# A change to a kernel

A Trainium2 kernel in raw Bass. Each change is traced through the code before it is run; then its result is given, and at the end why.

## The inputs

From the reference program:

~~~python
D_MODEL = 1024
BATCH = 1
SEQ = 512
DEPTH = 2
HEAD_DIM = 64
MIX_WIDTH = D_MODEL
A_HEADS = 4
DIFF_QK_DIM = HEAD_DIM // 2
DIFF_V_DIM = HEAD_DIM
B_HEADS = 6
C_HEADS = 6
DILATED_PATTERNS = ((128, 1), (512, 4), (2048, 16))
Q_BLOCK = 128
ROPE_THETA = 10000.0
D_FF = 2816
CONV_WIDTH = 3
NORM_EPS = 1e-6
SUBLN_EPS = 1e-5
FORGET_BIAS_INIT = 4.0
A_Q = A_HEADS * 2 * DIFF_QK_DIM
A_K = A_HEADS * 2 * DIFF_QK_DIM
A_V = A_HEADS * DIFF_V_DIM
B_W = B_HEADS * HEAD_DIM
C_W = C_HEADS * HEAD_DIM
IN_COLS = A_Q + A_K + A_V + 3 * B_W + 3 * C_W + C_HEADS
DEPTH_2 = 1
CHUNK = 64
N_MEM = 256
D_MIX = D_MODEL
D_RNN = D_MIX // 2
D_ATT = D_MIX - D_RNN
N_RNN_BLOCKS = 8
RNN_BLOCK = D_RNN // N_RNN_BLOCKS
CONV_WIDTH_2 = 4
RG_LRU_C = 8.0
N_ATT_HEADS = 8
ATT_HEAD_DIM = D_ATT // N_ATT_HEADS
LEFT_CHUNKS = 8
BAND = (LEFT_CHUNKS + 1) * CHUNK
REL_CLIP = 128
N_XHEADS = 4
XHEAD_DIM = D_MODEL // N_XHEADS
N_GROUPS = 4
EXPERTS_PER_GROUP = 8
N_EXPERTS = N_GROUPS * EXPERTS_PER_GROUP
def setup_inputs(seed=0):
    out = dict(first_inputs(seed))
    for name, value in second_inputs(seed + 1).items():
        if name != "x":
            out[name + "_2"] = value
    return out
def setup_inputs(seed=0):
    import zlib
    import numpy as np
    out = dict(_drawn_inputs(seed))
    spreads = {}
    factors = {'g_attn': 3.802,
     'subln_g': 3.404,
     'g_mlp': 3.593,
     'conv_b': 3.867,
     'rnn_ba_2': 8.0,
     'rnn_bx_2': 4.858,
     'gn_att_w_2': 3.18,
     'ln2_w_2': 8.0,
     'mem_norm_w_2': 8.0,
     'router_group_b_2': 64.0,
     'router_expert_b_2': 38.352,
     'final_norm_w_2': 7.772,
     'ln3_w_2': 8.0}
    for name, (base, spread) in spreads.items():
        noise = np.random.default_rng([zlib.crc32(name.encode()), seed]).standard_normal(out[name].shape)
        drawn = base * np.exp(spread * noise) if base else spread * noise
        out[name] = jnp.asarray(drawn.astype(out[name].dtype))
    for name, factor in factors.items():
        out[name] = (out[name] * factor).astype(out[name].dtype)
    return out
~~~

## The kernel

This version passes the check below. Parts that the changes do not touch are left out, as marked.

~~~python
import math
from contextlib import ExitStack
import numpy as np
import concourse.bass as bass
from concourse import mybir
P = 128
T = 512
NT = T // P
D = 1024
KD = D // P
DEPTH = 2
HD = 64
A_HEADS, B_HEADS, C_HEADS = 4, 6, 6
HEADS = A_HEADS + B_HEADS + C_HEADS
PAIRS = HEADS // 2
# ... lines 16 to 19 left out
QUARTER = 256
RING = 5
NEG = -1.0e30
NORM_EPS, SUBLN_EPS, EPS2 = 1e-6, 1e-5, 1e-6
D_RNN = 512
CT = D_RNN // P
W_CONV2 = 4
HEADS2 = 8
XHEADS, XDIM = 4, 256
NMEM = 256
# ... lines 30 to 34 left out
SUB = 64
# ... lines 36 to 40 left out
SPARE = {q: n for n, q in enumerate(q for q in range(TURNS) if TURN[q] is None)}
COLUMN = [EXPERTS + len(SPARE) * (b // TURNS) + SPARE[b % TURNS] if TURN[b % TURNS] is None else 8 * (b // TURNS) + TURN[b % TURNS] for b in range(BLOCKS)]
IN_SLOTS, OUT_SLOTS, UP_SLOTS, DOWN_SLOTS = 12, 4, FH, (FH + 1) // 2
SLOTS = IN_SLOTS + OUT_SLOTS + 2 * (UP_SLOTS + DOWN_SLOTS)
assert SLOTS == 50 and SLOTS % RING == 0
HALVES = [2] * (IN_SLOTS + OUT_SLOTS) + ([2] * (UP_SLOTS + DOWN_SLOTS - 1) + [0]) * 2
CUM = [sum(HALVES[:i]) for i in range(SLOTS + 1)]
# ... lines 48 to 53 stand in the diff
MOD_BLOCKS = 6 * D // MOD_COLS
MOD_CHUNKS = MOD_BLOCKS * KD
# ... lines 56 to 76 left out
E_LN1, E_CW, E_CB, E_BA, E_BX, E_LAM, E_GR, E_GA, E_LN2, E_MEM, E_LN3, E_FIN = 0, 8, 24, 28, 32, 36, 40, 44, 48, 56, 64, 72
# ... lines 78 to 80 left out
K_ID, K_ON, K_OD, K_OR, K_BO, K_RA, K_RB, K_TRI = (6 * T + P * i for i in range(8))
K_SEL = K_TRI + P
# ... lines 83 to 102 left out
def tiles_before(jobs):
    return [sum(1 if job[0] == "A" else 2 for job in jobs[:i]) for i in range(len(jobs) + 1)]
JOBS = jobs_of_layer()
# ... lines 106 to 108 left out
UNITS = 2 * len(JOBS)
PTILES = tiles_before(JOBS)[-1]
JOBS2 = [("D", pair, 2 * pair, qb) for pair in range(HEADS2 // 2) for qb in range(NT)]
# ... lines 112 to 119 left out
PIECE = KD * QUARTER // 2
CH_ATT = sum(3 if job[0] == "A" else 1 for job in JOBS)
CH_LAYER = 4 + CH_NORM + CH_ROPE * len(ROPE) + N_LOGSIG + CH_ATT + CH_MLP * FT
def build(nc, a):
    with ExitStack() as ctx:
        def sb(name, shape, dt=F32):
            return ctx.enter_context(nc.sbuf_tensor(name, shape, dt))
        def sem(name):
            return ctx.enter_context(nc.semaphore(name))
        shared = {"hT": [P, KD, T], "arena": [P, 26624], "S": [P, NS, T], "tmp": [P, 6 * T], "kc": [P, NK]}
        with ExitStack() as twins:
            hT_r, arena_r, S_r, tmp_r, kc_r = [twins.enter_context(nc.sbuf_tensor(n + "_r", shape, F32R)) for n, shape in shared.items()]
        hT, arena, S, tmp, kc = [sb(n, shape) for n, shape in shared.items()]
# ... lines 133 to 141 left out
        h_lo = arena_r[:, 22528:26624].rearrange("p (k t) -> p k t", k=KD)
# ... lines 143 to 148 left out
        onesR, blk64 = kc[:, K_OR:K_OR + P], kc[:, K_BO:K_BO + P]
        toep = sb("toep", [P, 2, T])
        sq = tmp[:, 0:2 * T].rearrange("p (b t) -> p b t", b=2)
        hn = tmp[:, 2 * T:4 * T].rearrange("p (b t) -> p b t", b=2)
        raw, t1 = sq, hn
        rot = tmp[:, 4 * T:6 * T].rearrange("p (b t) -> p b t", b=2)
# ... lines 155 to 159 left out
        std = sb("std", [P, T])
        rs = sb("rs", [P, T])
        pcall = sb("pcall", [P, DEPTH, NCOL])
        pc = sb("pc", [P, NCOL])
        pc2 = sb("pc2", [P, NPRM2 + 16])
# ... lines 165 to 174 left out
        epsc = sb("epsc", [P, 3])
# ... lines 176 to 194 left out
        blkM = sb("blkM", [P, EXPERTS], I32)
        psum = ctx.enter_context(nc.psum_tensor("bank", [P, 8, 512], F32))
# ... lines 197 to 203 stand in the diff
        xr = S
        xc = qk[:, 0:CT, :]
        r_gate = [hn[:, 0, :], hn[:, 1, :], rot[:, 0, :], rot[:, 1, :]]
        i_gate = [S[:, c, :] for c in range(CT)]
        h_rec = [gpad[:, 0, 0:T], gpad[:, 1, 0:T]]
        xq = qk[:, 0:8, :]
        xk = big[:, 8 * T:12 * T].rearrange("p (k m) -> p k m", k=KD)
# ... lines 211 to 216 stand in the diff
        row_ids, block_ids = kc[:, K_RA:K_RA + P], kc[:, K_RB:K_RB + BLOCKS]
        ering = arena[:, 0:24576].rearrange("p (r c) -> p r c", r=6)
# ... lines 219 to 223 left out
        xtok = [S[:, 2 * t:2 * t + 2, :].rearrange("p a t -> p (a t)") if t < 2 else tmp[:, 2 * T + (t - 2) * D:2 * T + (t - 1) * D] for t in range(NT)]
# ... lines 225 to 281 left out
                eng.wait_ge(s["tiles_done"], tiles(l, CUM[i + 1]))
            else:
                eng.wait_ge(s["down_done"], l * 2 * KD + (2 * KD + (KD if i < SLOTS - 1 else 2 * KD)))
        def w_slot(memory, i, piece):
            at = (i % RING) * 2 * PIECE + piece * PIECE
            return memory[:, at:at + PIECE]
        def proj_lo(memory, i, piece):
            at = (i % PROJ_RING) * 2 * PIECE + piece * PIECE
            return memory[:, at:at + PIECE]
        def proj_hi(i, piece):
            at = (PROJ_RING + i % 2) * 2 * PIECE + piece * PIECE
# ... lines 293 to 297 left out
        def pieces2(i):
            return pieces(DEPTH, 0) + 2 * i
        def next_layer(l):
            return nc.s_assert_within(l + 1, 1, DEPTH - 1, skip_runtime_bounds_check_because="the branch is taken for l < DEPTH - 1 only")
        def tiles(l, n):
            return l * TILES + TILES + n
        block = ctx.enter_context(nc.Block())
        @block.sync
        def _(sp):
# ... lines 307 to 335 left out
                    sp.wait_ge(s["tiles_done"], base(TILES, CUM[j + 1]))
                else:
                    sp.wait_ge(s["down_done"], base(2 * KD, KD if j < SLOTS - 1 else 2 * KD))
            def load(p, dst, src):
                n, w = dst.shape[1:]
                for h in range(2):
                    at = (slice(0, P), slice(h * n // 2, (h + 1) * n // 2)) if n > 1 else (slice(0, P), slice(0, 1), slice(h * w // 2, (h + 1) * w // 2))
# ... lines 343 to 386 left out
                        sp.wait_ge(s["tiles_done"], tiles(l, 2))
# ... lines 388 to 411 left out
            for m, w in enumerate(("rnn_wa_2", "rnn_wx_2")):
# ... lines 413 to 416 left out
            sp.dma_start(gcol[:, :], a["ln3_cols"]).then_inc(s["router_in"], 16)
            sp.dma_start(rb[:, :], bass.AP(a["router_b"].tensor, 0, [[0, P], [1, NR]])).then_inc(s["router_in"], 16)
# ... lines 419 to 425 stand in the diff
                        slot_free(DEPTH, i)
                    else:
                        sp.wait_ge(s["tiles_done"], tiles(DEPTH, 2 * (i - PROJ_RING) + 2))
                    load(i % PROJ_RING, wring[:, i % PROJ_RING, :, :], w[:, :, c * QUARTER:(c + 1) * QUARTER])
# ... lines 430 to 460 left out
            sp.wait_ge(s["tiles_done"], tiles(DEPTH, 2 * SLOTS2))
# ... lines 462 to 483 left out
        def _(pe):
            mm = nc.tensor.matmul
            pe.sem_inc(s["tiles_done"], TILES)
# ... lines 487 to 500 left out
            def keep_busy(b, n, width=T):
                for _ in range(n):
                    mm(b[:, 0:width], onesD, one6[:, 0:width], start=True, stop=True)
# ... lines 504 to 535 left out
            def proj_mm(b, i, k, j, lo, start, stop):
                at = (k % 4) * QUARTER + j * P
# ... lines 538 to 553 left out
                            ins.then_inc(s["tiles_done"], 1)
            def proj_token(b, i, j, lo, between=None):
                for t in range(2):
# ... lines 557 to 559 left out
                    for k in range(KD):
                        at = (k % 4) * QUARTER
# ... lines 562 to 569 left out
            def mem_feature(b, i, j):
                for k in range(KD):
                    at = (k % 4) * QUARTER + j * P
                    w_h, w_l = proj_hi(i, k // 4)[:, at:at + P], proj_lo(arena_r, i, k // 4)[:, at:at + P]
                    mm(b[:, 0:NMEM], w_h, mem_part(mem_hi, k), start=k == 0, stop=False)
                    mm(b[:, 0:NMEM], w_h, mem_part(mem_lo, k), start=False, stop=False)
                    ins = mm(b[:, 0:NMEM], w_l, mem_part(mem_hi, k), start=False, stop=k == KD - 1)
                return ins
            def mem_token(b, i, t):
                for k in range(KD):
                    at = (k % 4) * QUARTER
                    w_h, w_l = proj_hi(i, k // 4)[:, at:at + QUARTER], proj_lo(arena_r, i, k // 4)[:, at:at + QUARTER]
                    x_h, x_l = mem_part(mem_hi, k, t * P, t * P + P), mem_part(mem_lo, k, t * P, t * P + P)
                    mm(b[:, 0:QUARTER], x_h, w_h, start=k == 0, stop=False)
                    mm(b[:, 0:QUARTER], x_l, w_h, start=False, stop=False)
                    ins = mm(b[:, 0:QUARTER], x_h, w_l, start=False, stop=k == KD - 1)
                return ins
            def normed_lo(k):
# ... lines 588 to 599 left out
            def attention(jobs, U, N, J, Q, scores, lows=None, copied=None, beside=None):
                n = len(jobs)
                tile0 = tiles_before(jobs)
                for j in range(n + LAG + 1):
                    if j < n:
                        if j >= 2:
                            pe.wait_ge(s["max_ready"], U + 2 * (j - 1))
                        scores(jobs[j], [bank[(2 * j + m) % NS] for m in range(2)])
                    if beside is not None:
                        beside(j)
                    if LAG <= j < n + LAG:
                        jj = j - LAG
                        if jj == 0 and copied is not None:
                            pe.wait_ge(s["o_copied"], copied)
                        for tile in range(tile0[jj], tile0[jj + 1]):
                            u = 2 * jj + tile - tile0[jj]
                            pe.wait_ge(s["p_ready"], N + (tile + 1))
                            if tile >= 2:
                                pe.wait_ge(s["pt_ready"], N + (tile - 1))
                            for kb in range(jobs[jj][3] + 1):
                                ins = nc.tensor.transpose(bank[4 + tile % 2][:, kb * P:(kb + 1) * P], probs(u)[:, kb * P:(kb + 1) * P], ident)
                            ins.then_inc(s["t_done"], 1)
                    if j >= LAG + 1:
                        jj = j - LAG - 1
                        _, _, g, qb = jobs[jj]
                        pe.wait_ge(s["pt_ready"], N + tile0[jj + 1])
                        if qb == 0 and g >= 4:
                            pe.wait_ge(s["o_copied"], Q + (g // 2 - 1))
                            if lows is not None and g >= 8:
                                pe.wait_ge(s["o_low"], lows + (g // 2 - 3))
                        for kb in range(qb + 1):
                            for tile in range(tile0[jj + 1] - 2, tile0[jj + 1]):
                                head = g + tile - (tile0[jj + 1] - 2)
                                ins = mm(bank[6 + g // 2 % 2][HD * (head % 2):HD * (head % 2) + HD, qb * P:(qb + 1) * P], v[:, kb, head * HD:(head + 1) * HD],
                                         turned(tile)[:, kb * P:(kb + 1) * P], start=kb == 0, stop=kb == qb)
                        ins.then_inc(s["pv_done"], 1)
            def layer_scores(job, banks):
# ... lines 637 to 644 left out
                if kind == "C":
                    for m in range(2):
                        at = K_SEL + (2 * h + m) * P
# ... lines 648 to 681 left out
            with pe.Fori(0, DEPTH) as l:
# ... lines 683 to 685 left out
                for h in range(2 * IN_SLOTS + 1):
                    if h < 2 * IN_SLOTS:
# ... lines 688 to 692 left out
                        if h == 0:
                            def arrived(k):
# ... lines 695 to 699 left out
                            half(bank[h % 2], i, j, normed_lo, lambda: [early(l, n) for n in early_slots(h, 0)]).then_inc(s["tiles_done"], 1)
# ... lines 701 to 744 left out
                    ins.then_inc(s["tiles_done"], 1)
# ... lines 746 to 750 left out
                    proj_half(bank[d % 2], i, j, normed_lo).then_inc(s["tiles_done"], 1)
# ... lines 752 to 763 left out
                for hh in range(2):
# ... lines 765 to 777 left out
                                ins.then_inc(s["tiles_done"], 1)
                        i += 1
                    for c in range(DOWN_SLOTS):
                        pe.wait_ge(s["lo_ready"], pieces(l, i + 1))
                        both = range(min(2, FH - 2 * c))
                        parts = [(j, d0, d0 + 4) for d0 in (0, 4) for j in both] if c == 0 else [(j, 0, KD) for j in both]
                        for j, d0, d1 in parts:
# ... lines 785 to 793 left out
                            if f < FH - 1 and d1 == KD:
                                ins.then_inc(s["tiles_done"], 1)
                        i += 1
            L = DEPTH
            pe.wait_ge(s["mem_scaled"], 2)
            pe.wait_ge(s["x_updated"], 54)
            for k in range(KD):
# ... lines 801 to 806 stand in the diff
                    pe.wait_ge(s["lo_ready"], pieces2(i + 1))
                if h >= 2:
                    pe.wait_ge(s["acc_copied"], L * 24 + h - 1)
                if h == 0:
                    def arrived(k):
# ... lines 812 to 819 left out
                elif h >= 2:
                    half = proj_half if h < 16 else proj_token
                    half(bank[h % 2], i, j, normed_lo).then_inc(s["tiles_done"], 1)
                if h == 2:
                    pe.wait_ge(s["rs_ready"], DEPTH + 1)
                    for t in range(NT):
                        ins = nc.tensor.transpose(bank[6][:, t * P:(t + 1) * P], late_scale[:, t * P:(t + 1) * P], ident)
# ... lines 827 to 832 stand in the diff
                    if c >= 2:
                        pe.wait_ge(s["gates_ready"], 2 * (c - 1))
                    for m in range(2):
                        mm(bank[2 + 2 * (c % 2) + m][:, :], wgate[:, m, c, :], xc[:, c, :], start=True, stop=True).then_inc(s["gate_done"], 1)
            acc2 = L * 24 + 2 * IN2
            pe.wait_ge(s["acc_copied"], acc2)
            pe.wait_ge(s["gates_ready"], 2 * CT)
            def scores2(job, banks):
                _, pair, _, qb = job
                w = (qb + 1) * P
                for m in range(2):
                    p0 = HD * m
# ... lines 845 to 857 stand in the diff
                    pe.wait_ge(s["fin_gain"], 2)
                mm(bank[7][0:SUB, :], wrt_pad[:, k * NR:k * NR + SUB], xT[:, k, :], start=k == 0, stop=k == KD - 1)
                ins = mm(bank[7][SUB:P, :], onesD[:, 0:SUB], sq[:, k % 2, :], start=k == 0, stop=k == KD - 1)
                ins.then_inc(s["sq_used" if k < KD - 1 else "logits_done"], 1)
# ... lines 862 to 866 left out
            def to_x(i0, first, lo, arrived, chunk=None):
                for d in range(KD):
                    i, j = i0 + d // 2, d % 2
                    if j == 0:
                        pe.wait_ge(s["lo_ready"], pieces2(i + 1))
                    if d >= 2:
                        pe.wait_ge(s["x_updated"], first + d - 1)
                        proj_half(bank[d % 2], i, j, lo).then_inc(s["tiles_done"], 1)
                        if chunk is not None:
                            if d == 2:
                                chunk(0)
                            chunk(d - 1)
                    elif d == 0:
                        proj_pair(i, lo, arrived)
# ... lines 881 to 904 stand in the diff
                pe.wait_ge(s["acc_copied"], acc2 + 16 + (h - 1 if h else 0))
                if h == 0:
                    def arrived(k):
                        pe.wait_ge(s["h_ready"], 6 * KD + (k + 1))
                        pe.wait_ge(s["h_lo_ready"], 6 * KD + (k + 1))
                    proj_pair(i, normed_lo, arrived)
                elif h >= 2:
                    proj_half(bank[h % 2], i + h // 2, h % 2, normed_lo).then_inc(s["tiles_done"], 1)
            i += 4
            pe.wait_ge(s["acc_copied"], acc2 + 24)
            U, J, G = L * UNITS + UNITS2, L * PTILES + PTILES2, L * len(JOBS) + len(JOBS2)
# ... lines 916 to 942 left out
            def arrived(k):
# ... lines 944 to 1094 left out
                mm(bank[last_bank[c][t]][:, :], last_of[:, t * P:(t + 1) * P], ysb[:, 1, c * T:(c + 1) * T], start=t >= 2, stop=True).then_inc(s["tiles_done"], 1)
# ... lines 1096 to 1105 left out
        def _(act):
# ... lines 1107 to 1111 left out
            def norm_sum(n, before, b=7, also=None):
                for k in range(KD):
# ... lines 1114 to 1116 left out
                    if k >= 2:
                        act.wait_ge(s["sq_used"], n * KD + (k - 1))
                    af(sq[:, k % 2, :], xT[:, k, :], ACT.Square).then_inc(s["sq_ready"], 1)
                act.wait_ge(s["sq_used"], n * KD + KD)
                af(std[:, :], bank[b][:, :], ACT.Sqrt, bias=epsc[:, 0:1]).then_inc(s["std_ready"], 1)
            def norm_shift(n, shift):
                for k in range(KD):
                    act.wait_ge(s["hn_ready"], n * KD + (k + 1))
                    af(hT_r[:, k, :], hn[:, k % 2, :], ACT.Identity, bias=pc[:, shift + k:shift + k + 1]).then_inc(s["h_ready"], 1)
# ... lines 1126 to 1132 stand in the diff
                for j in range(n + LAG + 1):
                    if j < n:
                        w = (jobs[j][3] + 1) * P
                        for u in (2 * j, 2 * j + 1):
                            act.wait_ge(s["max_ready"], U + (u + 1))
                            af(probs(u)[:, 0:w], probs(u)[:, 0:w], ACT.Exp, scale=-1.0, bias=mx[:, 1, u % 8:u % 8 + 1],
                               accum_out=mx[:, 2, u % 8:u % 8 + 1]).then_inc(s["exp_done"], 1)
                        if after is not None:
                            after(jobs[j])
                    if LAG <= j < n + LAG:
                        jj = j - LAG
                        w = (jobs[jj][3] + 1) * P
                        for tile in range(tile0[jj], tile0[jj + 1]):
                            act.wait_ge(s["t_done"], N + (tile + 1))
                            if tile >= 4:
                                act.wait_ge(s["pv_done"], J + (job_of[tile - 4] + 1))
                            af(turned(tile)[:, 0:w], bank[4 + tile % 2][:, 0:w], ACT.Copy).then_inc(s["pt_ready"], 1)
                    if j >= LAG + 2 and last_of_pair(jobs[j - LAG - 2]):
# ... lines 1151 to 1156 stand in the diff
            def early(l, n):
                if 2 <= n < EARLY + 2:
                    job = n - 2
                    w = (JOBS[job][3] + 1) * P
                    act.wait_ge(s["t_done"], l * PTILES + (job + 1))
                    if job >= 2:
                        act.wait_ge(s["pv_done"], l * len(JOBS) + (job - job % 2))
                    af(turned(job % 2)[:, 0:w], bank[4][:, 0:w], ACT.Copy).then_inc(s["pt_ready"], 1)
# ... lines 1165 to 1181 left out
                    act.wait_ge(s["tiles_done"], tiles(l, CUM[j + 1]))
                elif HALVES[j]:
                    act.wait_ge(s["tiles_done"], l * TILES + CUM[j + 1])
# ... lines 1185 to 1188 left out
            def proj_split2(i):
                w_wait2(act, i)
                if i >= 2:
                    act.wait_ge(s["tiles_done"], tiles(DEPTH, 2 * (i - 1)))
                elif HALVES[SLOTS - 2 + i]:
                    act.wait_ge(s["tiles_done"], DEPTH * TILES + CUM[SLOTS - 1 + i])
                else:
                    act.wait_ge(s["down_done"], DEPTH * 2 * KD + 2 * KD)
                for piece in range(2):
                    af(proj_hi(i, piece), proj_lo(arena, i, piece), ACT.Copy).then_inc(s["hi_ready"], 1)
# ... lines 1199 to 1228 left out
                    act.wait_ge(s["tiles_done"], tiles(l, h + 1))
# ... lines 1230 to 1281 left out
                    act.wait_ge(s["tiles_done"], l * TILES + (TILES + CUM[IN_SLOTS + OUT_SLOTS + n] + 2))
# ... lines 1283 to 1291 left out
            L = DEPTH
# ... lines 1293 to 1320 left out
            for h in range(2 * IN2):
                if h >= 16:
                    act.wait_ge(s["tiles_done"], tiles(L, h + 1))
                    if h == 16:
                        act.wait_ge(s["acc_copied"], L * 24 + 16)
                        act.wait_ge(s["rs_ready"], DEPTH + 2)
                    c, t0 = (h - h % 2 - 16) * P, 2 * (h % 2)
                    for t in range(2):
                        ins = af(v[:, t0 + t, c:c + 2 * P], bank[h % 2][:, t * 2 * P:(t + 1) * 2 * P], ACT.Copy, scale=token_rs[:, t0 + t:t0 + t + 1])
# ... lines 1330 to 1335 stand in the diff
                    af(sq[:, h % 2, :], xT[:, h - 2, :], ACT.Square).then_inc(s["sq_ready"], 1)
                if h == FIN_AT:
                    act.wait_ge(s["sq_used"], (2 * L + 2) * KD)
                    af(std[:, :], bank[7][:, :], ACT.Sqrt, bias=epsc[:, 0:1]).then_inc(s["std_ready"], 1)
                if 4 <= h < 8:
                    c = h - 4
                    for m, g in enumerate((r_gate[c], i_gate[c])):
                        act.wait_ge(s["gate_done"], 2 * c + m + 1)
                        at = (E_BA, E_BX)[m] + c
# ... lines 1345 to 1351 left out
                if h == 10:
                    act.wait_ge(s["acc_copied"], L * 24 + 8)
                for c in {10: (0, 1), 11: (2, 3)}.get(h, ()):
                    af(g_rec[:, c, :], g_rec[:, c, :], ACT.Gelu_apprx_tanh).then_inc(s["rec_g"], 1)
                for c in {13: (0, 1), 14: (2, 3)}.get(h, ()):
                    act.wait_ge(s["rec_u"], c + 1)
                    af(r_gate[c], r_gate[c], ACT.Sqrt).then_inc(s["rec_s"], 1)
            def next_bias(job):
# ... lines 1360 to 1411 stand in the diff
                if j < n:
                    act.wait_ge(s["max_ready"], U + j + 1)
                    if j >= NS:
                        act.wait_ge(s["t_done"], J + j - NS + 1)
                    af(S[:, j % NS, 0:NMEM], bank[j % NS][:, 0:NMEM], ACT.Exp, scale=XDIM ** -0.5, bias=mx[:, 1, j % 8:j % 8 + 1],
# ... lines 1417 to 1504 left out
                    act.wait_ge(s["tiles_done"], tiles(DEPTH, 2 * SLOTS2) + 2 * t + 2)
# ... lines 1506 to 1511 left out
        def _(dve):
            vec = nc.vector
            base = [0, 0]
            def link(ins):
                base[1] += 1
                ins.then_inc(s["chain"], 1)
                dve.wait_ge(s["chain"], base[0] + base[1])
            def stt(out, in0, sc, in1, op0, op1):
                return vec.scalar_tensor_tensor(out=out, in0=in0, scalar=sc, in1=in1, op0=op0, op1=op1)
# ... lines 1521 to 1585 left out
                    vec.tensor_tensor(rs[:, :], sq[:, 0, :], sq[:, 1, :], ALU.add).then_inc(s["sq_used"], 2)
                elif k > 1:
                    dve.wait_ge(s["sq_used"], n * KD + k)
                    vec.tensor_tensor(rs[:, :], rs[:, :], sq[:, k % 2, :], ALU.add).then_inc(s["sq_used"], 1)
# ... lines 1590 to 1621 left out
            def norm_rest(done, k, at=0):
                dve.wait_ge(s["h_ready"], done + (k + 1))
                vec.tensor_tensor(h_lo[:, at + k, :], hn[:, k % 2, :], hT_r[:, at + k, :], ALU.subtract).then_inc(s["h_lo_ready"], 1)
# ... lines 1625 to 1627 left out
                    vec.tensor_tensor(proj_lo(arena_r, i, piece), proj_lo(arena, i, piece), proj_hi(i, piece), ALU.subtract).then_inc(s["lo_ready"], 1)
            def proj_rest2(i):
                for piece in range(2):
                    dve.wait_ge(s["hi_ready"], pieces2(i) + (piece + 1))
                    vec.tensor_tensor(proj_lo(arena_r, i, piece), proj_lo(arena, i, piece), proj_hi(i, piece), ALU.subtract).then_inc(s["lo_ready"], 1)
# ... lines 1633 to 1636 left out
                    vec.tensor_tensor(w_slot(arena_r, i, piece), w_slot(arena, i, piece), w_hi[i % 2][piece], ALU.subtract).then_inc(s["lo_ready"], 1)
# ... lines 1638 to 1646 left out
            def attention(jobs, U, N, mask_of, before=None, after=None):
                n = len(jobs)
                tile0 = tiles_before(jobs)
                for j in range(n + 1):
                    if j < n:
                        w = (jobs[j][3] + 1) * P
                        if before is not None:
                            before(jobs[j])
                        for m in range(2):
                            u = 2 * j + m
                            dve.wait_ge(s["s_done"], U + (u + 1))
                            if j >= NS:
                                dve.wait_ge(s["t_done"], N + tile0[j - NS + 1])
                            c = u % 8
                            vec.memset(small[:, 54 + u % 4:55 + u % 4], 0.0)
                            vec.tensor_tensor_reduce(probs(u)[:, 0:w], bank[u % NS][:, 0:w], mask_of(jobs[j], m)[:, T - w:T], 1.0, 3.0e38,
                                                     ALU.add, ALU.min, mx[:, 1, c:c + 1]).then_inc(s["max_ready"], 1)
                    if j >= 1:
                        jj = j - 1
                        w = (jobs[jj][3] + 1) * P
                        u0, u1, c = 2 * jj, 2 * jj + 1, 2 * jj % 8
                        dve.wait_ge(s["exp_done"], U + (u1 + 1))
                        link(vec.reciprocal(mx[:, 0, c:c + 2], mx[:, 2, c:c + 2]))
                        r0, r1 = mx[:, 0, c:c + 1], mx[:, 0, c + 1:c + 2]
                        for u, r in ((u0, r0), (u1, r1)):
                            vec.tensor_scalar(probs(u)[:, 0:w], probs(u)[:, 0:w], r, None, ALU.mult).then_inc(s["p_ready"], 1)
                    if after is not None:
                        after(j)
# ... lines 1675 to 1733 left out
            with dve.Fori(0, DEPTH) as l:
# ... lines 1735 to 1778 left out
                attention(LATER, l * UNITS + 2 * EARLY, l * PTILES + EARLY, lambda job, m: kc[:, K_MB:K_MB + T] if job[0] == "B" else kc[:, K_MA:K_MA + T],
                          after=lambda j: (first_squares(l, j), out_rest(l, j)))
# ... lines 1781 to 1788 left out
                    dve.wait_ge(s["tiles_done"], tiles(l, CUM[IN_SLOTS] + d + 1))
# ... lines 1790 to 1825 left out
                                    vec.tensor_scalar(mem_tok[:, m, :], mem_tok[:, m, :], small[:, 26 + m:27 + m], None, ALU.mult).then_inc(s["mem_scaled"], 1)
# ... lines 1827 to 1831 left out
            L = DEPTH
# ... lines 1833 to 1846 left out
                dve.wait_ge(s["tiles_done"], tiles(L, h + 1))
# ... lines 1848 to 1865 left out
            def rec_root(c):
                dve.wait_ge(s["rec_t"], c + 1)
                link(vec.tensor_scalar(h_rec[c % 2], r_gate[c], 1.0, None, ALU.add))
                link(vec.reciprocal(h_rec[c % 2], h_rec[c % 2]))
                stt(r_gate[c], h_rec[c % 2], 2.0, r_gate[c], ALU.mult, ALU.mult).then_inc(s["rec_u"], 1)
            def rec_scan(c):
                dve.wait_ge(s["rec_s"], c + 1)
                dve.wait_ge(s["rec_in"], c + 1)
                link(vec.tensor_tensor(xc[:, c, :], xc[:, c, :], r_gate[c], ALU.mult))
                dve.wait_ge(s["rec_a"], c + 1)
# ... lines 1876 to 1881 stand in the diff
            proj_rest2(2)
            conv2(1)
# ... lines 1884 to 1918 left out
            proj_rest2(8)
            for c in range(CT):
                rec_scan(c)
                if c == 1:
# ... lines 1923 to 1932 stand in the diff
                        dve.wait_ge(s[f"toep_in{h % 4}"], 16 * (h // 4 + 1))
                        bias = bias_of(h)
# ... lines 1935 to 1954 stand in the diff
                    add_to_x(d, bank[d % 2], None)
                    if d in (1, 3):
                        proj_rest2(i + 2 + d // 2)
                    if beside is not None:
                        beside(d)
# ... lines 1960 to 1980 stand in the diff
                    out_low(2 * g + dt, L * PAIRS + HEADS2 // 2 + 2 * g + dt + 1, o_lo[2 * g + dt], bank[6 + dt][:, :])
            U = L * UNITS + UNITS2
            n = XHEADS * NT
            for j in range(n + 1):
                if j < n:
                    c = j % 8
                    dve.wait_ge(s["s_done"], U + j + 1)
                    link(vec.tensor_reduce(mx[:, 0, c:c + 1], bank[j % NS][:, 0:NMEM], AX.X, ALU.max))
                    vec.tensor_scalar(mx[:, 1, c:c + 1], mx[:, 0, c:c + 1], -XDIM ** -0.5, None, ALU.mult).then_inc(s["max_ready"], 1)
                if j >= 1:
# ... lines 1991 to 1993 left out
                    buf = S[:, (j - 1) % NS, 0:NMEM]
# ... lines 1995 to 1998 left out
            dve.wait_ge(s["router_in"], 48)
            vec.memset(wrt_pad[:, KD * NR:(KD - 1) * NR + SUB], 0.0)
# ... lines 2001 to 2007 stand in the diff
            vec.reciprocal(token_scale, token_std).then_inc(s["rs_ready"], 1)
            dve.wait_ge(s["rs_ready"], DEPTH + 3)
            tt = vec.tensor_tensor
            for t in range(NT):
                ins = stt(rlog[:, t, :], bank[6][:, t * P:t * P + NR], token_scale[:, t:t + 1], rb[:, :], ALU.mult, ALU.add)
# ... lines 2013 to 2095 left out
            def expert_act(b, first=False):
                if not first:
                    dve.wait_ge(s["actT_turned"], b)
                for half in range(2):
                    at = slice(half * SUB, (half + 1) * SUB)
# ... lines 2101 to 2149 left out
                    dve.wait_ge(s["tiles_done"], tiles(DEPTH, 2 * SLOTS2) + 2 * t + c + 1)
# ... lines 2151 to 2250 left out
~~~

## The check

Each version is built for the chip and then run in the instruction-level simulator with its race detector on. The run must end, and the outputs must be finite and agree with the reference within bounds. A version can fail by a data race, a semaphore race, a deadlock, NaN or inf, wrong values, a read of memory that it has not written, or a refusal by the build. The simulator fills memory that was never written with NaN and refuses most reads of bytes that still belong to an earlier tile.

## Change 1, to the kernel above

~~~diff
--- before.py
+++ after.py
@@ -48,6 +48,11 @@
 TILES = CUM[SLOTS]
 IN2, OUT2 = 10, 4
 SLOTS2 = IN2 + OUT2 + 16
+XK_AT = IN2
+OUT_AT = XK_AT + 4
+XV_AT = OUT_AT + OUT2
+XQ_AT = XV_AT + 4
+XO_AT = XQ_AT + 4
 PROJ = IN_SLOTS + OUT_SLOTS
 PROJ_RING = 3
 MOD_COLS = 2 * D
@@ -197,7 +202,7 @@
         bank = [psum[:, i, :] for i in range(8)]
         mem_tok = arena[:, 24576:26624].rearrange("p (m c) -> p m c", m=2)
         memT = kc[:, 0:KD * NMEM].rearrange("p (k m) -> p k m", k=KD)
-        mem_hi = arena_r[:, 10240 + 16 * T:10240 + 24 * T].rearrange("p (t c) -> p t c", t=NT)[:, :, 0:T]
+        mem_hi = arena_r[:, 10240 + 4 * T:10240 + 8 * T].rearrange("p (t c) -> p t c", t=NT)
         mem_full = kc[:, 0:KD * NMEM].rearrange("p (t c) -> p t c", t=NT)
         mem_lo = kc_r[:, 0:KD * NMEM].rearrange("p (t c) -> p t c", t=NT)
         late_scale, token_rs = kc[:, K_SEL:K_SEL + T], small[:, 0:NT]
@@ -211,6 +216,7 @@
         xv = big[:, 12 * T:16 * T].rearrange("p (m c) -> p m c", m=2)
         o2 = v[:, :, T:2 * T]
         a_rec, g_rec = o2, qk[:, 4:8, :]
+        squares = [sq[:, 0, :], sq[:, 1, :], rot[:, 0, :], rot[:, 1, :]]
         o_lo = [kc_r[:, d * T:(d + 1) * T] if d < 6 else arena_r[:, 22528 + d * T:22528 + (d + 1) * T] for d in range(KD)]
         row_is = wgate[:, :, :, :]
         block_is = toep[:, 1, 0:2 * NT * BLOCKS].rearrange("p (j t b) -> p j t b", j=2, t=NT)
@@ -419,7 +425,7 @@
             sp.wait_ge(s["tiles_done"], tiles(DEPTH - 1, CUM[SLOTS - DOWN_SLOTS]))
             sp.dma_start(mem_tok, a["mem_2"].rearrange("b (m p) d -> p (b m) d", p=P)).then_inc(s["mem_in"], 16)
             i = 0
-            for name, n in (("w_in_2", IN2), ("w_out_2", OUT2), ("xk_w_2", 4), ("xv_w_2", 4), ("xq_w_2", 4), ("xo_w_2", 4)):
+            for name, n in (("w_in_2", IN2), ("xk_w_2", 4), ("w_out_2", OUT2), ("xv_w_2", 4), ("xq_w_2", 4), ("xo_w_2", 4)):
                 w = a[name][0].rearrange("(k p) n -> p k n", p=P)
                 for c in range(n):
                     if i < PROJ_RING:
@@ -801,6 +807,9 @@
                 for m in range(2):
                     ins = nc.tensor.transpose(bank[2 + k // 2][:, (k % 2 * 2 + m) * P:(k % 2 * 2 + m + 1) * P], mem_tok[:, m, k * P:(k + 1) * P], ident)
                 ins.then_inc(s["mem_turned"], 1)
+            def group_sum(grp, total):
+                pe.wait_ge(s["sq_used"], 6 * KD + CT * grp + CT - 1)
+                mm(bank[7][:, :], onesR, total, start=True, stop=True).then_inc(s["sq_used"], 1)
             for h in range(2 * IN2):
                 i, j = divmod(h, 2)
                 if j == 0:
@@ -827,6 +836,9 @@
                     ins.then_inc(s["mem_turned"], 1)
                 if h == KD + 3:
                     norm_summed(2 * L + 1)
+                if h == 2 * IN2 - 3:
+                    pe.wait_ge(s["std_ready"], 2 * L + 2)
+                    group_sum(0, late_scale)
                 if 4 <= h < 8:
                     c = h - 4
                     pe.wait_ge(s["conv2_ready"], c + 1)
@@ -845,13 +857,15 @@
                     mm(banks[m][:, 0:w], qk[p0:p0 + HD, 8 + pair, qb * P:(qb + 1) * P], qk[p0:p0 + HD, 12 + pair, 0:w],
                        start=True, stop=True).then_inc(s["s_done"], 1)
             attention(JOBS2, L * UNITS, L * PTILES, L * len(JOBS), L * PAIRS, scores2)
-            pe.wait_ge(s["o_copied"], L * PAIRS + HEADS2 // 2)
-            for grp in range(2):
-                if grp:
-                    pe.wait_ge(s["std_ready"], 7)
-                for k in range(CT):
-                    pe.wait_ge(s["sq_ready"], 6 * KD + CT * grp + k + 1)
-                    mm(bank[7][:, :], onesR, sq[:, k % 2, :], start=k == 0, stop=k == CT - 1).then_inc(s["sq_used"], 1)
+            pe.wait_ge(s["mem_scaled"], 4)
+            for h in range(8):
+                if h % 2 == 0:
+                    pe.wait_ge(s["lo_ready"], pieces2(XK_AT + h // 2 + 1))
+                if h >= 2:
+                    pe.wait_ge(s["acc_copied"], acc2 + h - 1)
+                if h == 3:
+                    group_sum(1, std[:, :])
+                mem_feature(bank[h % 2], XK_AT + h // 2, h % 2).then_inc(s["tiles_done"], 1)
             def route_chunk(k):
                 pe.wait_ge(s["sq_ready"], 8 * KD + k + 1)
                 if k == 0:
@@ -881,24 +895,19 @@
                 if chunk is not None:
                     chunk(KD - 1)
             def arrived(k):
-                if k == CT:
-                    keep_busy(bank[5], 3)
                 pe.wait_ge(s["h_ready"], 5 * KD + (k + 1))
                 pe.wait_ge(s["h_lo_ready"], 5 * KD + (k + 1))
-            to_x(IN2, 64, normed_lo, arrived)
+            pe.wait_ge(s["acc_copied"], acc2 + 8)
+            to_x(OUT_AT, 64, normed_lo, arrived)
             norm_summed(7)
-            i = IN2 + OUT2
             pe.wait_ge(s["x_updated"], 72)
-            for h in range(16):
+            for h in range(8):
                 if h % 2 == 0:
-                    pe.wait_ge(s["lo_ready"], pieces2(i + h // 2 + 1))
-                if h == 0:
-                    pe.wait_ge(s["mem_scaled"], 4)
+                    pe.wait_ge(s["lo_ready"], pieces2(XV_AT + h // 2 + 1))
                 if h >= 2:
-                    pe.wait_ge(s["acc_copied"], acc2 + h - 1)
-                half = mem_feature if h < 8 else mem_token
-                half(bank[h % 2], i + h // 2, h % 2).then_inc(s["tiles_done"], 1)
-            i += 8
+                    pe.wait_ge(s["acc_copied"], acc2 + 8 + h - 1)
+                mem_token(bank[h % 2], XV_AT + h // 2, h % 2).then_inc(s["tiles_done"], 1)
+            i = XQ_AT
             for h in range(8):
                 if h % 2 == 0:
                     pe.wait_ge(s["lo_ready"], pieces2(i + h // 2 + 1))
@@ -1126,7 +1135,7 @@
             def norm_hi(k, hn0):
                 act.wait_ge(s["hn_ready"], hn0 + (k + 1))
                 af(hT_r[:, k, :], hn[:, k % 2, :], ACT.Copy).then_inc(s["h_ready"], 1)
-            def attention(jobs, U, N, J, out, after=None):
+            def attention(jobs, U, N, J, out, after=None, tail=None):
                 n = len(jobs)
                 tile0 = tiles_before(jobs)
                 job_of = [i for i in range(n) for _ in range(tile0[i + 1] - tile0[i])]
@@ -1151,6 +1160,8 @@
                         pair = jobs[j - LAG - 2][2] // 2
                         act.wait_ge(s["pv_done"], J + (j - LAG - 1))
                         af(out(pair), bank[6 + pair % 2][:, :], ACT.Copy).then_inc(s["o_copied"], 1)
+                if tail is not None:
+                    tail()
                 pair = jobs[n - 1][2] // 2
                 act.wait_ge(s["pv_done"], J + n)
                 af(out(pair), bank[6 + pair % 2][:, :], ACT.Copy).then_inc(s["o_copied"], 1)
@@ -1330,6 +1341,15 @@
                     ins.then_inc(s["acc_copied"], 1)
                 if h % 2 and h < 2 * IN2 - 1:
                     proj_split2((h + 1) // 2 + 1)
+                if h == 2 * IN2 - 5:
+                    for k in range(CT):
+                        act.wait_ge(s["rec_ready"], k + 1)
+                        af(S[:, k, :], xc[:, k, :], ACT.Square).then_inc(s["sq_ready"], 1)
+                if h == 2 * IN2 - 3:
+                    for k in range(2):
+                        af(mem_hi[:, 2 * k:2 * k + 2, :], mem_full[:, 2 * k:2 * k + 2, :], ACT.Copy).then_inc(s["mem_ready"], 1)
+                    act.wait_ge(s["sq_used"], 6 * KD + CT)
+                    af(late_scale, bank[7][:, :], ACT.Sqrt, bias=epsc[:, 0:1]).then_inc(s["std_ready"], 1)
                 if 2 <= h < KD + 2:
                     if h >= 4:
                         act.wait_ge(s["sq_used"], (2 * L + 1) * KD + (h - 3))
@@ -1360,52 +1380,50 @@
                 if job[3] == NT - 1 and job[2] + 4 < HEADS2:
                     for m in range(2):
                         load_bias(job[2] + 4 + m)
-            attention(JOBS2, L * UNITS, L * PTILES, L * len(JOBS), lambda p: o2[:, p, :], next_bias)
-            for grp in range(2):
-                q0 = 6 * KD + CT * grp
+            attention(JOBS2, L * UNITS, L * PTILES, L * len(JOBS), lambda p: o2[:, p, :], next_bias, lambda: proj_split2(XK_AT + 1))
+            def take_key(h):
+                act.wait_ge(s["tiles_done"], tiles(L, 2 * XK_AT + h + 1))
+                af(xk[:, h, :], bank[h % 2][:, 0:NMEM], ACT.Copy).then_inc(s["acc_copied"], 1)
+            def group_hi(grp):
                 for k in range(CT):
-                    act.wait_ge(s["sq_used"], q0 + k - 1)
-                    if grp:
-                        act.wait_ge(s["o_copied"], L * PAIRS + k + 1)
-                        src = o2[:, k, :]
-                    else:
-                        act.wait_ge(s["rec_ready"], k + 1)
-                        src = xc[:, k, :]
-                    af(sq[:, k % 2, :], src, ACT.Square).then_inc(s["sq_ready"], 1)
-                if grp:
-                    for k in range(CT):
-                        act.wait_ge(s["g_ready"], k + 1)
-                        af(hT_r[:, k, :], hn[:, k % 2, :], ACT.Copy).then_inc(s["h_ready"], 1)
-                act.wait_ge(s["sq_used"], q0 + CT)
-                af(std[:, :], bank[7][:, :], ACT.Sqrt, bias=epsc[:, 0:1]).then_inc(s["std_ready"], 1)
+                    act.wait_ge(s["g_ready"], CT * grp + k + 1)
+                    af(hT_r[:, CT * grp + k, :], S[:, k, :], ACT.Copy).then_inc(s["h_ready"], 1)
             for k in range(CT):
-                act.wait_ge(s["g_ready"], CT + k + 1)
-                af(hT_r[:, CT + k, :], hn[:, k % 2, :], ACT.Copy).then_inc(s["h_ready"], 1)
-            proj_split2(IN2 + 1)
+                af(squares[k], o2[:, k, :], ACT.Square).then_inc(s["sq_ready"], 1)
+            take_key(0)
+            proj_split2(XK_AT + 2)
+            take_key(1)
+            group_hi(0)
+            act.wait_ge(s["sq_used"], 7 * KD)
+            af(std[:, :], bank[7][:, :], ACT.Sqrt, bias=epsc[:, 0:1]).then_inc(s["std_ready"], 1)
+            take_key(2)
+            take_key(3)
+            proj_split2(XK_AT + 3)
+            take_key(4)
+            take_key(5)
+            proj_split2(OUT_AT)
+            group_hi(1)
+            take_key(6)
+            take_key(7)
+            proj_split2(OUT_AT + 1)
             def beside_out2(k):
                 if k in (0, 3, 6):
-                    proj_split2(IN2 + 2 + k // 3)
-                if k in (1, 2):
-                    af(mem_hi[:, 2 * k - 2:2 * k, :], mem_full[:, 2 * k - 2:2 * k, :], ACT.Copy).then_inc(s["mem_ready"], 1)
+                    proj_split2(OUT_AT + 2 + k // 3)
             norm_sum(7, 64, also=beside_out2)
-            proj_split2(IN2 + OUT2 + 1)
-            for h in range(16):
-                act.wait_ge(s["tiles_done"], tiles(L, 2 * (IN2 + OUT2) + h + 1))
-                if h < 8:
-                    af(xk[:, h, :], bank[h % 2][:, 0:NMEM], ACT.Copy).then_inc(s["acc_copied"], 1)
-                else:
-                    c = (h - 8) // 2 * QUARTER
-                    af(xv[:, h % 2, c:c + QUARTER], bank[h % 2][:, 0:QUARTER], ACT.Copy).then_inc(s["acc_copied"], 1)
+            proj_split2(XV_AT + 1)
+            for h in range(8):
+                act.wait_ge(s["tiles_done"], tiles(L, 2 * XV_AT + h + 1))
+                c = h // 2 * QUARTER
+                af(xv[:, h % 2, c:c + QUARTER], bank[h % 2][:, 0:QUARTER], ACT.Copy).then_inc(s["acc_copied"], 1)
                 if h % 2:
-                    if h < KD:
-                        norm_hi(h - 1, 4 * KD)
-                        norm_hi(h, 4 * KD)
-                    proj_split2(IN2 + OUT2 + (h + 1) // 2 + 1)
+                    norm_hi(h - 1, 4 * KD)
+                    norm_hi(h, 4 * KD)
+                    proj_split2(XV_AT + (h + 1) // 2 + 1)
             for h in range(8):
-                act.wait_ge(s["tiles_done"], tiles(L, 2 * (IN2 + OUT2 + 8) + h + 1))
+                act.wait_ge(s["tiles_done"], tiles(L, 2 * XQ_AT + h + 1))
                 af(xq[:, h, :], bank[h % 2][:, :], ACT.Copy).then_inc(s["acc_copied"], 1)
                 if h % 2:
-                    proj_split2(IN2 + OUT2 + 8 + (h + 1) // 2 + 1)
+                    proj_split2(XQ_AT + (h + 1) // 2 + 1)
             U, J, G = L * UNITS + UNITS2, L * PTILES + PTILES2, L * len(JOBS) + len(JOBS2)
             n = XHEADS * NT
             for j in range(n + 4):
@@ -1876,6 +1894,12 @@
                 link(vec.tensor_tensor_scan(h_rec[c % 2], a_rec[:, c, :], xc[:, c, :], 0.0, ALU.mult, ALU.add))
                 dve.wait_ge(s["rec_g"], c + 1)
                 vec.tensor_tensor(xc[:, c, :], h_rec[c % 2], g_rec[:, c, :], ALU.mult).then_inc(s["rec_ready"], 1)
+            def group_total(grp, total, parts):
+                for k in range(1, CT):
+                    dve.wait_ge(s["sq_ready"], 6 * KD + CT * grp + k + 1)
+                    if k > 1:
+                        dve.wait_ge(s["sq_used"], 6 * KD + CT * grp + k - 1)
+                    vec.tensor_tensor(total, parts[0] if k == 1 else total, parts[k], ALU.add).then_inc(s["sq_used"], 1)
             take(0)
             take(1)
             conv2(0)
@@ -1923,10 +1947,15 @@
                     take(14)
             take(15)
             proj_rest2(9)
+            dve.wait_ge(s["acc_copied"], L * 24 + 16)
+            group_total(0, late_scale, [S[:, k, :] for k in range(CT)])
             norm_recip(2 * L + 1)
             for k in range(KD):
                 stt(xT[:, k, :], xT[:, k, :], pc2[:, E_FIN + k:E_FIN + k + 1], rs[:, :], ALU.mult, ALU.mult).then_inc(s["x_updated"], 1)
             proj_rest2(10)
+            for k in range(2):
+                dve.wait_ge(s["mem_ready"], KD + k + 1)
+                vec.tensor_tensor(mem_lo[:, 2 * k:2 * k + 2, :], mem_full[:, 2 * k:2 * k + 2, :], mem_hi[:, 2 * k:2 * k + 2, :], ALU.subtract).then_inc(s["mem_scaled"], 1)
             def ready_bias(job):
                 if job[3] == 0:
                     for h in (job[2], job[2] + 1):
@@ -1935,20 +1964,31 @@
                         link(vec.tensor_scalar(bias, bias, -1.0, None, ALU.mult))
                         link(vec.memset(bias[0:HD, T - HD:T], -NEG))
             attention(JOBS2, L * UNITS, L * PTILES, lambda job, m: bias_of(job[2] + m), ready_bias)
-            for grp, g in enumerate((E_GR, E_GA)):
-                dve.wait_ge(s["std_ready"], 7 + grp)
-                link(vec.reciprocal(rs[:, :], std[:, :]))
-                src = (xc, o2)[grp]
+            def group_scaled(grp):
+                src, g = ((xc, E_GR), (o2, E_GA))[grp]
+                for k in range(CT):
+                    stt(S[:, k, :], src[:, k, :], pc2[:, g + k:g + k + 1], rs[:, :], ALU.mult, ALU.mult).then_inc(s["g_ready"], 1)
+            def group_rest(grp):
                 for k in range(CT):
                     at = CT * grp + k
-                    if at >= 2:
-                        dve.wait_ge(s["h_ready"], 5 * KD + (at - 1))
-                        dve.wait_ge(s["h_lo_ready"], 5 * KD + (at - 1))
-                    stt(hn[:, k % 2, :], src[:, k, :], pc2[:, g + k:g + k + 1], rs[:, :], ALU.mult, ALU.mult).then_inc(s["g_ready"], 1)
-                    if k >= 1:
-                        norm_rest(5 * KD + CT * grp, k - 1, CT * grp)
-                norm_rest(5 * KD + CT * grp, CT - 1, CT * grp)
-            proj_rest2(IN2 + 1)
+                    dve.wait_ge(s["h_ready"], 5 * KD + (at + 1))
+                    vec.tensor_tensor(h_lo[:, at, :], S[:, k, :], hT_r[:, at, :], ALU.subtract).then_inc(s["h_lo_ready"], 1)
+            dve.wait_ge(s["std_ready"], 7)
+            link(vec.reciprocal(rs[:, :], late_scale))
+            dve.wait_ge(s["t_done"], L * PTILES + tiles_before(JOBS2)[len(JOBS2) - 2])
+            group_scaled(0)
+            proj_rest2(XK_AT + 1)
+            group_total(1, std[:, :], squares)
+            proj_rest2(XK_AT + 2)
+            group_rest(0)
+            dve.wait_ge(s["std_ready"], 8)
+            link(vec.reciprocal(rs[:, :], std[:, :]))
+            proj_rest2(XK_AT + 3)
+            dve.wait_ge(s["h_lo_ready"], 5 * KD + CT)
+            group_scaled(1)
+            proj_rest2(OUT_AT)
+            group_rest(1)
+            proj_rest2(OUT_AT + 1)
             def to_x(i, beside=None):
                 for d in range(KD):
                     dve.wait_ge(s["tiles_done"], tiles(L, 2 * i + d + 1))
@@ -1960,21 +2000,17 @@
             def beside_out2(d):
                 if 1 <= d <= SUMMED:
                     sum_square(7, d - 1)
-                if d in (4, 5):
-                    t = 2 * (d - 4)
-                    dve.wait_ge(s["mem_ready"], KD + d - 3)
-                    vec.tensor_tensor(mem_lo[:, t:t + 2, :], mem_full[:, t:t + 2, :], mem_hi[:, t:t + 2, :], ALU.subtract).then_inc(s["mem_scaled"], 1)
                 if d == KD - 1:
-                    proj_rest2(IN2 + OUT2)
+                    proj_rest2(XV_AT)
             def beside_query(k):
                 if k % 2:
-                    proj_rest2(IN2 + OUT2 + 2 + k // 2)
+                    proj_rest2(XV_AT + 2 + k // 2)
             dve.wait_ge(s["x_updated"], 64)
-            to_x(IN2, beside_out2)
-            proj_rest2(IN2 + OUT2 + 1)
+            to_x(OUT_AT, beside_out2)
+            proj_rest2(XV_AT + 1)
             norm_recip(8)
             norm_split(6 * KD, E_LN2, beside_query)
-            for i in range(IN2 + OUT2 + 6, IN2 + OUT2 + 14):
+            for i in range(XV_AT + 6, XO_AT + 2):
                 proj_rest2(i)
             def cross_rest(g):
                 for dt in range(2):
@@ -2001,7 +2037,7 @@
             for k in range(KD):
                 ins = vec.tensor_scalar(wrt[:, k, :], wrt[:, k, :], pc2[:, E_LN3 + k:E_LN3 + k + 1], None, ALU.mult)
             ins.then_inc(s["fin_gain"], 1)
-            to_x(IN2 + OUT2 + 12)
+            to_x(XO_AT)
             dve.wait_ge(s["logits_done"], 1)
             vec.tensor_copy(rs[0:NR, :], bank[7][0:NR, :]).then_inc(s["logits_out"], 1)
             dve.wait_ge(s["std_ready"], 10)
~~~

### Trace

1. The diff, in order.
- Constants: `XK_AT`=10, `OUT_AT`=14, `XV_AT`=18, `XQ_AT`=22, `XO_AT`=26.
- `mem_hi` moves to `arena_r` columns 12288 to 14336. `squares` names four tiles of `tmp`.
- SP: the xk weights load before w_out.
- PE: `group_sum` on bank 7 at h=17 and at key tile 3. The key tiles follow attention at once, and the value tiles come after `to_x`.
- ACT: a `tail` hook; squares of xc into `S` at h=15; `mem_hi` copies and a Sqrt into `late_scale` at h=17; squares of o2, `take_key` and `group_hi` after attention.
- DVE: `group_total`, early `mem_lo`, `group_scaled` and `group_rest`, new `proj_rest2` order.

2. Slots. SP order is 10 w_in, 4 xk, 4 w_out, 4 xv, 4 xq, 4 xo, so the starts are 0, 10, 14, 18, 22, 26, the same as the constants. ACT splits: up to 10 in the h loop, 11 in the tail, 12 after `take_key(0)`, 13, 14, 15, then 16 to 18 in `beside_out2`, then 19. DVE rests: 10, 11, 12, 13, 14, 15, then `to_x` with 16 and 17, `beside_out2` with 18, then 19. The orders agree.

3. Does the new `mem_hi` overwrite something live? It starts 4T past column 10240, and old `mem_hi` at 16T shared the rows of `v`; the layout suggests `qk[:, 4:8]`, that is `g_rec`, though the line defining `qk` is left out. The last read of `g_rec` is in `rec_scan(3)`, which increments `rec_ready` to 4. ACT waits `rec_ready` 1 to 4 at h=15 and writes `mem_hi` at h=17, so the reads are over. Later `xq` writes there after `tiles_done` of the query tiles, which the PE issues behind the last `mem_token`; matmuls complete in order. Closed.

4. Squares of xc in `S` at h=15. `S` held `i_gate`. `rec_scan` waits `rec_in` before `rec_ready`, and ACT waits all four of those. Closed on the printed lines.

5. Counts for group 0. `sq_ready` goes 48 to 52. DVE runs k=1,2,3: waits `sq_ready` 50, 51, 52, and `sq_used` 49 and 50 before k=2 and k=3, which order the running sum after itself. `sq_used` reaches 51; `group_sum(0)` waits 48+0+3=51 and makes it 52; ACT waits 52. `late_scale` is overwritten after `acc_copied` L*24+16, so takes 0 to 15 are complete. Bank 7 is free because the PE waits `std_ready` 6, the earlier Sqrt out of it. The position of FIN_AT is not printed; a value of 16 or less suffices.

6. Deadlock at h=15 to 17? ACT at h=15 waits `rec_ready` 4, whose `rec_s` inputs were issued at h=13 and 14. Split 9 comes first and needs 16 tiles; tile 15 on the PE needs `acc_copied` 14, which DVE gives on its own queue without ACT h>=15. At h=17 the PE increments `tiles_done` before `group_sum`, and DVE reaches `group_total(0)` after rest 9, split at h=15. No cycle.

7. `group_scaled(0)` writes all of `S` after `t_done` of `tiles_before(JOBS2)[14]` = 28 tiles. Are tiles 28 to 31 in `S`? The DVE attention waits `tile0[j - NS + 1]` with NS=4, so it reuses probabilities after four jobs, eight tiles; `S` holds four tiles. If tiles 24 to 27 are the `S` half, 28 is exactly right. The definition of `probs` is left out, so no fault is shown here.

8. After attention on the PE. Banks 0 and 1 are reused by `mem_feature` after all `p_ready` waits, so DVE has read the scores. `xk` overwrites queries only after `tiles_done` of a tile issued behind attention. `acc_copied` runs acc2+1 to +8 for keys, +9 to +16 for values, then +17 onward for queries, matching the PE waits.

9. The squares of o2 on ACT. The attention routine ends with `act.wait_ge(s["pv_done"], J + n)` and `af(out(pair), bank[6 + pair % 2][:, :], ACT.Copy).then_inc(s["o_copied"], 1)`, which for pair 3 writes `o2[:, 3, :]`. The next instructions are `af(squares[k], o2[:, k, :], ACT.Square)`, k=0 to 3. Does a wait separate writer and reader? The removed block had `act.wait_ge(s["o_copied"], L * PAIRS + k + 1)` for precisely this; the new loop has none.

10. Can another line order it? The `tail` hook runs before the last copy, so its waits do not cover it. For pairs 0 and 1 the PE's wait on `o_copied` before pair 3 (Q+2), then `pv_done`, returns an order to ACT. For pair 3 nothing waits on the copy's completion before Square k=3; only three squares sit between. The Trainium skill on the Vector engine records that a same-engine read after write needs a semaphore, and reports stale reads also for a ScalarE accumulator output used next. A FIFO issue queue therefore does not close it. The rest of the kernel keeps that discipline, with `link` and with self-waits such as `rs_ready`.

11. Group 1 counts: `sq_ready` 53 to 56; DVE waits 54 to 56 and brings `sq_used` to 55; `group_sum(1)` waits 48+4+3=55 and makes it 56; ACT waits 7*8=56. `group_sum` sits before key tile 3, which needs `acc_copied` acc2+2, and `take_key(1)` precedes ACT's wait. No cycle. `std` was last read by `norm_recip` long before.

12. `S` is rewritten by `group_scaled(1)` after `h_ready` 5*KD+4 and `h_lo_ready` 5*KD+CT, so both readers of group 0 are done. `rs` is rewritten after `group_rest(0)`, whose `h_ready` waits imply `g_ready` complete. `to_x` starts after `acc_copied` acc2+8, which frees banks 0 and 1.

13. Weighing: counts, slots and buffers close on the printed lines, and no deadlock shows. The one open access is ACT's Square of `o2[:, 3, :]` straight behind ACT's copy into it, with the `o_copied` wait removed. It occurs on every schedule and is an unordered read after write, so the forecast is a data race reported by the detector. What remains for a pass is that the detector counts ACT's own order as enough.

Verdict before the run: it fails with a data race (chance of passing: 24 in 100).

### Result

The version failed with a data race.

~~~text
RaceCondition: Single-core race (core 0)
READ(arena) without proper synchronization with prior op WRITE(arena) which is Activation instruction #950, but this READ is only synchronized with Activation instructions through #947.
Prior Instruction I-14322 : ACT Activation wait:S[pv_done]>=96 out=[dt.float32@arena_set+22016:[[26624, 128], [1, 512]]] in=[dt.float32@bank_set+3584:[[4096, 128], [1, 512]], 0, 1, 0] func=ActivationFunctionType.Copy  update:S[o_copied]++1
Current Instruction I-14326 : ACT Activation out=[dt.float32@tmp_set+2560:[[3072, 128], [1, 512]]] in=[dt.float32@arena_set+22016:[[26624, 128], [1, 512]], 0, 1, 0] func=ActivationFunctionType.Square  update:S[sq_ready]++1
~~~

## Trying a fix

Steps 9 and 10 found this. I-14322 is the last `o_copied` copy, into `o2[:, 3, :]` (arena 22016), Activation #950. I-14326 is the k=3 Square into `squares[3]` (tmp 2560), ordered only through #947. The removed `o_copied` wait must return.

~~~diff
--- before.py
+++ after.py
@@ -1390,4 +1390,5 @@
                     af(hT_r[:, CT * grp + k, :], S[:, k, :], ACT.Copy).then_inc(s["h_ready"], 1)
             for k in range(CT):
+                act.wait_ge(s["o_copied"], L * PAIRS + k + 1)
                 af(squares[k], o2[:, k, :], ACT.Square).then_inc(s["sq_ready"], 1)
             take_key(0)
~~~

At k=3 ACT waits for `L * PAIRS + 4`, which its own last copy supplies, so the read is ordered and no cycle arises. The Square then also orders the reads of bank 7 before `group_sum(1)`, through `sq_ready` and `sq_used`. No count or space changes. The remaining risk is a fault that this race hid in the later code, above all the buffers behind left-out lines, such as `probs` and `qk`. Chance of passing: 83 in 100.

The patched version passed the check.

The run confirms that the restored wait orders the k=3 Square behind the copy and that no second fault shows in the check; the patched version was not run on a chip. The patch cures the fault. For k=0 to 2 the counts were already reached, so the same wait placed once, with `L * PAIRS + 4`, before k=3 would likely do.

## Why change 1 failed

The deciding rule is the one the detector applies: queue order on ScalarE does not order a read after a write. Before the change, the removed `act.wait_ge(s["o_copied"], L * PAIRS + k + 1)` stood before each Square of `o2`.

Whether a chip is harmed is open. The Trainium skill on the Vector engine measured stale same-engine reads for adjacent instructions, and found that one intervening Vector operation removed them. Here three Squares intervene on ScalarE.

The trace in hindsight. The forecast was right. Step 9 decided it, by pairing the last copy with the unguarded Square and noting the removed wait; step 10 ruled out the other orders. Both hold.

Step 10 accounts for pairs 0, 1 and 3 but leaves pair 2 open: its copy precedes later `pt_ready` copies, which the PE awaits before it raises the `pv_done` that ACT awaits. Step 10 also omits that the cited page's stale read vanished with one intervening operation.

Steps 3, 5 and 7 rested on left-out lines: the placement of `qk`, FIN_AT and `probs`. The patched version keeps all three arrangements and passed, so the check found no fault there. The result settles step 13's remaining doubt: ACT's own order does not count.

To carry over. When a rewritten loop reads what the same engine has just copied, check that the old loop's wait on that copy's semaphore came along, and test the last item separately, since other chains may order the earlier ones.
